# A change to a kernel

A Trainium2 kernel in raw Bass. Each change is traced through the code before it is run; then its result is given, and at the end why.

## The inputs

From the reference program:

~~~python
D_MODEL = 1024
BATCH = 1
SEQ = 1024
DEPTH = 2
CHUNK = 64
N_MIXERS = 3
HEAD_DIM = 64
ROPE_THETA = 10000.0
NORM_EPS = 1e-6
SWA_HEADS = D_MODEL // HEAD_DIM
SWA_KV_HEADS = SWA_HEADS // 8
SWA_GROUP = SWA_HEADS // SWA_KV_HEADS
SWA_WINDOW = 128
SWA_WINDOW_CHUNKS = SWA_WINDOW // CHUNK
SWA_KEYS = SWA_WINDOW_CHUNKS * CHUNK
SWA_Q_WIDTH = SWA_HEADS * HEAD_DIM
SWA_KV_WIDTH = SWA_KV_HEADS * HEAD_DIM
GMLP_BLOCK = 128
GMLP_WIDTH = 2 * D_MODEL
GMLP_GROUPS = 8
GMLP_GROUP_WIDTH = GMLP_WIDTH // GMLP_GROUPS
SB_HEADS = D_MODEL // HEAD_DIM
SB_BLOCK = 128
MLP_HIDDEN = 4 * D_MODEL
N_SWA_LAYERS = (DEPTH + N_MIXERS - 1) // N_MIXERS
N_GMLP_LAYERS = (DEPTH + N_MIXERS - 2) // N_MIXERS
N_SB_LAYERS = (DEPTH + N_MIXERS - 3) // N_MIXERS
MAX_POS_OFFSET = 4096
kernel_name = 'hybrid_chunk_causal_swa_gmlp_stickbreaking_trunk'
~~~

The reference program's inputs, by name, type and shape:

~~~text
x: float32 [1, 1024, 1024]
c: float32 [1, 1024]
positions: int32 [1, 1024]
norm1_gain: float32 [2, 1024]
norm2_gain: float32 [2, 1024]
mod_w: float32 [2, 1024, 6144]
mod_b: float32 [2, 6144]
swa_w_qkv: float32 [1, 1024, 1280]
swa_q_gain: float32 [1, 64]
swa_k_gain: float32 [1, 64]
swa_sinks: float32 [1, 16]
swa_w_o: float32 [1, 1024, 1024]
gmlp_w_uv: float32 [1, 1024, 4096]
gmlp_v_gain: float32 [1, 2048]
gmlp_w_s: float32 [1, 8, 128, 128]
gmlp_s_bias: float32 [1, 8, 128]
gmlp_w_o: float32 [1, 2048, 1024]
sb_w_qkv: float32 [0, 1024, 3072]
sb_w_o: float32 [0, 1024, 1024]
mlp_w1: float32 [2, 1024, 4096]
mlp_w2: float32 [2, 4096, 1024]
~~~

## The kernel

This version passes the check below. Parts that the changes do not touch are left out, as marked.

~~~python
import concourse.bass as bass
from concourse import mybir
from contextlib import ExitStack
D = 1024
S = 1024
P = 128
KC = D // P
HALF = 512
HEADS, KV, HD = 16, 2, 64
GROUP = HEADS // KV
CHUNK = 64
NCH = S // CHUNK
PAD = CHUNK
# ... lines 14 to 22 left out
PI = 3.1415925
TWO_PI = 6.283185307179586
LAG = 3
# ... lines 26 to 31 stand in the diff
U_MLP = [U_WO + 2 * KC, 0]
U_GV = U_MLP[0] + MLP_UNITS + KC
U_GU = U_GV + VCH
# ... lines 35 to 48 left out
SECOND = [U_WO + KC, U_GV - KC, U_MLP[1] - KC]
# ... lines 50 to 55 left out
def build(nc, x_in, c_in, pos_in, weights, mod_w, cols, mats, ws_in, bias_in, q_dram, v_dram, out):
# ... lines 57 to 61 left out
    with ctx:
        def sb(name, shape, dt=f32, where=ctx):
            return where.enter_context(nc.sbuf_tensor(name, shape, dt))
        def sem(name):
            return ctx.enter_context(nc.semaphore(name))
# ... lines 67 to 78 left out
        root = sb("root", [P, 4 * KC])
# ... lines 80 to 84 left out
        h_hi = sb("h_hi", [P, KC, S], f32r)
        h_lo = sb("h_lo", [P, KC, S], f32r)
        with ExitStack() as attn:
            kf = sb("kf", [P, PAD + S], f32, attn)
            vt = sb("vt", [P, PAD + S], f32, attn)
# ... lines 90 to 101 stand in the diff
        with ExitStack() as late:
            mod_late = sb("mod_late", [P, 2 * KC, S], where=late)
        with ExitStack() as gv:
# ... lines 105 to 123 left out
        pp = [ctx.enter_context(nc.psum_tensor(f"pp{i}", [P, S], f32)) for i in range(4)]
# ... lines 125 to 138 left out
        evac = [sem("evac0"), sem("evac1")]
# ... lines 140 to 146 left out
        mt_used = sem("mt_used")
# ... lines 148 to 154 left out
        q_rc, q_rb, q_bc, q_cs = sem("q_rc"), sem("q_rb"), sem("q_bc"), sem("q_cs")
        k_swap, k_roped, kf_in = sem("k_swap"), sem("k_roped"), sem("kf_in")
        q_turned = sem("q_turned")
# ... lines 158 to 164 stand in the diff
        pv_mm, o_hi, o_lo = (sem(n) for n in ("pv_mm", "o_hi", "o_lo"))
        sinks_in = sem("sinks_in")
        relu, hd_hi, hid = sem("relu"), sem("hd_hi"), sem("hid")
# ... lines 168 to 191 left out
        def score_tile(t):
            return (pp[0], pp[3])[t % 2][:, :].rearrange("p (a c) -> p a c", a=2)[:, :, 0:2 * (P + 1)].rearrange(
                "p a (b k) -> p a b k", b=2)
        def copied_by_vector(t):
            return t % 4 == 0
        def out_tokens(tile, u):
            quarter, n = u // (NCH // 2), 2 * (u % (NCH // 2))
# ... lines 199 to 224 left out
        def _(sp):
            sp.dma_start(cond[:, 0, :], c_in).then_inc(c_ld, 16)
            sp.dma_start(colt[:, :], cols).then_inc(const_in, 16)
            sp.dma_start(ones[:, :], mats[:, 1, :]).then_inc(const_in, 16)
            sp.dma_start(ident[:, :], mats[:, 0, :]).then_inc(const_in, 16)
            sp.dma_start(qa[:, 0, :].bitcast(i32), pos_in).then_inc(pos_s, 16)
            for i in range(4):
                sp.dma_start(x[:, 2 * i:2 * i + 2, :], x_in[:, 2 * i:2 * i + 2, :]).then_inc(x_ld[i], 16)
            for q in range(2 * KC):
                if q == KC:
                    for s in range(2):
                        sp.dma_start(w_raw[:, s, :, :], weights[(KC, 0)[s]]).then_inc(raw_in[s], 16)
                sp.dma_start(mod_first[:, q, :], mod_w[q]).then_inc(mf_in[q], 16)
            def load_block(pair, s, skip=0):
                sp.wait_ge(lo_done, pair * 2 + (s - 1))
                sp.dma_start(w_raw[:, s, :, :], weights[pair * 2 + (s + skip)]).then_inc(raw_in[s], 16)
            def load_down(layer, g, h, q):
                s = 1 - q % 2
                if q < 2:
                    sp.wait_ge(lo_done, mlp_pair(layer, g, h) * 2 + (4 + q))
                else:
                    sp.wait_ge(d_lo, phase(layer, g, h, 4 * DOWN_PAIRS, 4 * (q - 1) + 1))
                sp.dma_start(w_raw[:, s, :, :].rearrange("p (m c) f -> p m c f", m=2),
                             weights[bass.ds(g * 16 + (W_MLP[layer] + KC + 2 * q), 2), :, 4 * h:4 * h + 4, :]
                             .rearrange("m p c f -> p m c f")).then_inc(d_in[s], 16)
            def load_up(layer, g, h, r):
# ... lines 251 to 253 left out
                if r == 2:
                    sp.wait_ge(d_lo, phase(layer, g, h, 4 * DOWN_PAIRS, 1))
                elif r == 5:
                    sp.wait_ge(d_lo, phase(layer, g, h, 4 * DOWN_PAIRS, 4 * 3 + 1))
                else:
                    sp.wait_ge(lo_done, pair * 2 + (s - 1))
                sp.dma_start(w_raw[:, s, :, :],
                             weights[g * 16 + (W_MLP[layer] + n + KC * (n // KC))]).then_inc(raw_in[s], 16)
            def load_mlp(layer):
                sp.wait_ge(lo_done, U_MLP[layer] + 1)
                with sp.Fori(0, FAST) as g:
# ... lines 265 to 270 left out
                sp.wait_ge(d_lo, phase(layer, FAST, 0, 4 * DOWN_PAIRS, 1))
            def save_q(j):
                sp.wait_ge(q_cs, 2 * j + 2)
                for i in range(4):
                    head = 4 * (j // 2) + i
                    for part, src in ((0, oa), (1, ob)):
                        sp.dma_start(q_dram[:, j % 2, 32 * part:32 * part + 32, head, :].rearrange("n d t -> d n t"),
                                     src[32 * i:32 * i + 32, 1 - j % 2, :].rearrange("d (n t) -> d n t", t=CHUNK)).then_inc(q_out[j], 16)
            def load_query(u):
# ... lines 280 to 289 stand in the diff
            load_query(8)
            load_block(4, 1)
# ... lines 292 to 305 stand in the diff
            for t in range(NCH, STEPS):
                load_q(t)
            def load_blocks(first, last, skip):
                with sp.Fori(first, last) as pair:
# ... lines 310 to 319 left out
            for n in range(KC):
                sp.wait_ge(evac[n % 2], (UNITS - KC + n) // 2 + 1)
                sp.dma_start(out[n], x[:, n, :]).then_inc(saved, 16)
            sp.wait_ge(saved, 16 * KC)
        @block.gpsimd
        def _(pool):
            def split_lo(pair, s):
                pool.wait_ge(hi_done, pair * 2 + (s + 1))
                nc.gpsimd.tensor_tensor(out=w_lo[:, s, :, :], in0=w_raw[:, s, :, :],
                                        in1=w_hi[:, s, :, :].bitcast(f32), op=ALU.subtract).then_inc(lo_done, 1)
            nc.gpsimd.memset(kf[:, 0:PAD], 0.0).then_inc(pads, 1)
# ... lines 331 to 339 stand in the diff
                                        in1=small[:, b, 3, :].unsqueeze(2).to_broadcast([P, 4, P]),
                                        op=ALU.mult).then_inc(p_norm, 1)
# ... lines 342 to 347 stand in the diff
                a11, a12, a21, a22 = (raw_part(m, par, s) for m in range(2) for par in range(2))
                s1, s2, s4, s3 = (s_w[:, b, r, :, :] for r in range(4))
                pool.wait_ge(d_in[s], phase(layer, g, h, 32, 16 * (q // 2) + 16))
# ... lines 351 to 361 left out
            def mlp_weights(layer):
                with pool.Fori(0, FAST) as g:
                    for h in range(2):
                        pair = mlp_pair(layer, g, h)
                        split_lo(pair + 1, 0)
                        split_lo(pair + 1, 1)
                        split_lo(pair + 2, 0)
# ... lines 369 to 372 left out
                        split_lo(pair + 2, 1)
            def split_units(first, last):
                pool.wait_ge(lo_done, first * 2)
                with pool.Fori(first, last) as pair:
                    for s in range(2):
                        split_lo(pair, s)
            split_units(U_WO // 2 + 1, SECOND[0] // 2 + 1)
# ... lines 380 to 387 left out
        def _(act):
            def split_hi(pair, s):
                act.wait_ge(raw_in[s], pair * 16 + 16)
                if not static(pair) or pair:
                    act.wait_ge(gemm, pair * 2 + (s - 1))
                nc.scalar.activation(w_hi[:, s, :, :], w_raw[:, s, :, :], ACT.Copy).then_inc(hi_done, 1)
            def load_mod(q, slot):
                if not static(q) or q >= 2:
                    act.wait_ge(mt_used, q - 1)
# ... lines 397 to 412 left out
            def closing(pair0, n):
                def done(i, s, half):
                    pair = i + (pair0 + 4 * half)
                    split_hi(pair + 1, s)
                    act.wait_ge(evac[s], pair + 1)
# ... lines 418 to 438 left out
            nc.scalar.activation(cond[:, 1, :], cond[:, 0, :], ACT.Exp, scale=-1.0).then_inc(cexp, 1)
# ... lines 440 to 451 left out
            def head_roots(c, heads):
# ... lines 453 to 456 left out
                spread = tmp[:, 1, :].rearrange("p (b r h d) -> p b r h d", b=KC, h=heads, d=HD // 2)
                for r in range(4 // heads):
                    ins = nc.scalar.activation(spread[:, :, r, :, :],
                                               inv[:, 0:heads * KC].rearrange("p (b h) -> p b h", h=heads)
                                               .unsqueeze(3).to_broadcast([P, KC, heads, HD // 2]), ACT.Copy)
                ins.then_inc(q_rb, 1)
            def first_half(j):
                act.wait_ge(gemm, U_Q + 2 * j + 1)
                if j >= 2:
                    act.wait_ge(q_turned, j - 1)
                nc.scalar.activation(qa[:, 1 - j % 2, :], pp[1][:, :], ACT.Copy).then_inc(evac[1], 1)
                split_hi(j + 1, 1)
                act.wait_ge(evac[1], j + 1)
# ... lines 470 to 474 left out
            nc.scalar.activation(qa[:, 0, :], pp[0][:, :], ACT.Copy, scale=kgain).then_inc(evac[0], 1)
            split_hi(1, 0)
            act.wait_ge(evac[0], 1)
# ... lines 478 to 486 left out
            for j in range(4):
                slot = 1 - j % 2
                act.wait_ge(gemm, U_Q + 2 * j + 2)
                nc.scalar.activation(qb[:, slot, :], pp[0][:, :], ACT.Copy).then_inc(evac[0], 1)
                act.wait_ge(q_bc, j + 1)
                act.wait_ge(evac[0], j + 2)
                nc.scalar.activation(tmp[:, 1, :], qb[:, slot, :], ACT.Square).then_inc(q_sq, 1)
                split_hi(j + 2, 0)
                if j == 0:
                    act.wait_ge(k_roped, 2)
                    for g in range(KV):
                        for part in range(2):
                            act.dma_start(kf[64 * g + 32 * part:64 * g + 32 * part + 32, PAD:],
                                          oa[64 * part + 32 * g:64 * part + 32 * g + 32, 0, :]).then_inc(kf_in, 16)
                if j < 3:
                    load_mod(4 * j + 4, 0)
                    load_mod(4 * j + 5, 1)
                head_roots(j + 1, 4)
                if j < 3:
# ... lines 506 to 515 stand in the diff
            def exps(t):
                b = t % 4
                lo = PAD if t % NCH == 0 else 0
                sc = score_tile(t)
# ... lines 520 to 522 left out
                for r in range(4):
                    ins = nc.scalar.activation(pr[:, b, r, lo:], sc[:, r // 2, r % 2, lo:], ACT.Exp,
# ... lines 525 to 530 left out
                nc.scalar.activation(pt[:, t % 2, :], pp[1][:, columns_of(t % 2)], ACT.Copy).then_inc(p_cp[t % 2], 1)
            def out_high(u):
                act.wait_ge(pv_mm, u * 2 + 2)
                nc.scalar.activation(out_tokens(h_hi, u), out_bank(u), ACT.Copy).then_inc(o_hi, 1)
# ... lines 535 to 544 stand in the diff
                        act.wait_ge(gemm, (i + pair0) * 2 + (s + 1))
                        split_hi(i + (pair0 + 1), s)
            act.wait_ge(o_lo, NCH)
# ... lines 548 to 550 left out
            closing(U_WO // 2, 1)
# ... lines 552 to 572 left out
            def odd_high(layer, g, h, i):
                act.wait_ge(c_quad, pair_of(layer, g, h, i) * 2 + 2)
                act.wait_ge(evac[1], mlp_pair(layer, g, h) + (i + 1))
# ... lines 576 to 580 left out
            def mlp(layer):
# ... lines 582 to 585 left out
                with act.Fori(0, FAST) as g:
                    for h in range(2):
# ... lines 588 to 591 left out
                        split_hi(pair + 1, 0)
# ... lines 593 to 616 left out
                def up(i, s, tile):
# ... lines 618 to 626 left out
                    act.wait_ge(evac[s], pair + 1)
# ... lines 628 to 642 left out
            def v_unit(i, s):
# ... lines 644 to 649 left out
                nc.scalar.activation(tmp[:, s, :], pp[s][:, :], ACT.Gelu).then_inc(evac[s], 1)
# ... lines 651 to 680 left out
            for kb in range(2):
# ... lines 682 to 694 left out
                def gated(i, s, first=False, load=True):
# ... lines 696 to 703 left out
                    nc.scalar.activation(u_t[:, :], pp[s][:, :], ACT.Gelu).then_inc(evac[s], 1)
# ... lines 705 to 717 left out
        def _(dve):
# ... lines 719 to 728 left out
            def scale_add(tile, k, counter):
                V.scalar_tensor_tensor(out=mod_acc[:, :], in0=tile, scalar=cond[:, 2, bass.ds(k, 1)],
                                       in1=mod_acc[:, :], op0=ALU.mult, op1=ALU.add).then_inc(counter, 1)
            def mod_step(q, k, slot, loads):
                dve.wait_ge(mt_in[slot], loads * 16)
                if not static(q) or q:
                    dve.wait_ge(mt_used, q)
                scale_add(mod_t[:, slot, :], k, mt_used)
            def mod_part(part, tile=None):
                dve.wait_ge(mod_mm, part + 1)
                V.memset(mod_acc[:, :], 0.0).then_inc(acc_zero, 1)
                dve.wait_ge(acc_zero, part)
                V.tensor_reduce(out=col_sum[:, :], in_=(pp[3] if tile is None else tile)[:, :].rearrange("p (k c) -> p k c", c=P),
                                axis=X, op=ALU.add).then_inc(col_summed, 1)
                dve.wait_ge(col_summed, part + 1)
                V.tensor_tensor(out=mod[:, bass.ds(part, 1), :].rearrange("p a k -> p (a k)"),
                                in0=col_sum[:, :], in1=colt[:, bass.ds(part * KC + 4 * KC, KC)],
                                op=ALU.add).then_inc(mod_done, 1)
# ... lines 747 to 755 left out
            def norm(n):
                gains(n)
                dve.wait_ge(bc_done, 2)
                def scaled(k, s):
                    if not static(k) or k >= 2:
                        dve.wait_ge(h_done, k + (KC * n - 1))
                    V.scalar_tensor_tensor(out=tmp[:, s, :], in0=x[:, bass.ds(k, 1), :].rearrange("p a s -> p (a s)"),
                                           scalar=amp[:, n, bass.ds(k, 1)], in1=pp[2][:, :],
                                           op0=ALU.mult, op1=ALU.mult).then_inc(t_done, 1)
# ... lines 765 to 779 left out
            def closing(pair0, n, gate, late=False, first=None):
                def residual_half(i, s, half):
# ... lines 782 to 784 left out
                    V.scalar_tensor_tensor(out=xn, in0=pp[s][:, columns_of(half)], scalar=mod[:, gate, bass.ds(i * 2 + s, 1)],
                                           in1=xn, op0=ALU.mult, op1=ALU.add).then_inc(evac[s], 1)
# ... lines 787 to 792 left out
                def split_lo(u):
                    seq = pair0 * 2 + KC + u + 2
                    dve.wait_ge(hi_done, seq + 1)
                    dve.wait_ge(lo_done, seq)
                    V.tensor_tensor(out=w_lo[:, u % 2, :, :], in0=w_raw[:, u % 2, :, :],
                                    in1=w_hi[:, u % 2, :, :].bitcast(f32), op=ALU.subtract).then_inc(lo_done, 1)
# ... lines 799 to 808 left out
                def scaled(k, s, half):
                    if not static(k) or k >= 2:
                        dve.wait_ge(h_done, k + (split_count(n, half, 0) - 2))
                    V.scalar_tensor_tensor(out=tmp[:, s, columns_of(half)],
                                           in0=x[:, bass.ds(k, 1), columns_of(half)].rearrange("p a s -> p (a s)"),
                                           scalar=amp[:, n, bass.ds(k, 1)], in1=pp[2][:, columns_of(half)],
                                           op0=ALU.mult, op1=ALU.mult).then_inc(t_done, 1)
# ... lines 816 to 883 left out
            for part in range(2):
                acc = mod_acc[:, :] if part == 0 else tmp[:, 0, :]
                for k in range(KC):
# ... lines 887 to 890 left out
                    if k == 0:
                        V.tensor_scalar(acc, mod_first[:, q, :], cond[:, 2, 0:1], None, ALU.mult).then_inc(mf_used, 1)
                    else:
                        V.scalar_tensor_tensor(out=acc, in0=mod_first[:, q, :], scalar=cond[:, 2, k:k + 1],
                                               in1=acc, op0=ALU.mult, op1=ALU.add).then_inc(mf_used, 1)
# ... lines 896 to 907 left out
            own(V.tensor_scalar(sin[:, :], cos[:, :], inv_freq, None, ALU.mult))
            own(V.tensor_scalar(cos[:, :], sin[:, :], 1.0 / TWO_PI, MAGIC, ALU.mult, ALU.add))
            own(V.tensor_scalar(cos[:, :], cos[:, :], MAGIC, None, ALU.subtract))
            for part in (TWO_PI_1, TWO_PI_2, TWO_PI_3):
                own(V.scalar_tensor_tensor(out=sin[:, :], in0=cos[:, :], scalar=-part, in1=sin[:, :],
                                           op0=ALU.mult, op1=ALU.add))
            own(V.tensor_scalar(sin[:, :], sin[:, :], -PI, PI, ALU.max, ALU.min))
            own(V.scalar_tensor_tensor(out=cos[:, :], in0=sin[:, :], scalar=-1.0, in1=sin[:, :],
                                       op0=ALU.mult, op1=ALU.max))
            V.tensor_scalar(cos[:, :], cos[:, :], -1.0, PI / 2, ALU.mult, ALU.add).then_inc(angle, 1)
# ... lines 918 to 923 left out
            def head_reciprocals(c, heads):
                dve.wait_ge(q_sd, c + 1)
                V.reciprocal(inv[:, 0:heads * KC], root[:, 0:heads * KC]).then_inc(q_rc, 1)
# ... lines 927 to 930 left out
            own(V.tensor_tensor(out=oa[:, 0, :], in0=qa[:, 0, :], in1=cos[:, :], op=ALU.mult))
            own(V.tensor_tensor(out=qb[:, 0, :], in0=qb[:, 0, :], in1=sin[:, :], op=ALU.mult))
            for r, op in ((slice(0, 64), ALU.subtract), (slice(64, 128), ALU.add)):
                own(V.tensor_tensor(out=oa[r, 0, :], in0=oa[r, 0, :], in1=qb[r, 0, :], op=op))
            dve.wait_ge(q_bc, 1)
            V.tensor_tensor(out=oa[:, 0, :], in0=oa[:, 0, :], in1=pp[2][:, :], op=ALU.mult).then_inc(k_roped, 2)
            mods(2)
            def sinks(t, half):
# ... lines 939 to 951 stand in the diff
                turn(d, b, qgain_b, sin[:, :])
                own(V.tensor_tensor(out=c, in0=c, in1=d, op=ALU.subtract))
                head_reciprocals(j + 1, 4)
                turn(d, b, qgain_b, cos[:, :])
                turn(a, a, qgain_a, sin[:, :])
# ... lines 957 to 974 stand in the diff
                dve.wait_ge(p_exp, t + 1)
                if t >= 4:
                    dve.wait_ge(p_norm, t - 3)
# ... lines 978 to 980 left out
            def maxima(t):
                b = t % 4
                lo = PAD if t % NCH == 0 else 0
                sc = score_tile(t)
                dve.wait_ge(sc_mm, t + 1)
# ... lines 986 to 991 stand in the diff
            def probs_copy(t):
                dve.wait_ge(p_tr, t + 1)
                if t >= 2:
                    dve.wait_ge(pv_mm, t - 1)
                V.tensor_copy(pt[:, t % 2, :], pp[1][:, columns_of(t % 2)]).then_inc(p_cp[t % 2], 1)
            def out_low(u):
                dve.wait_ge(o_hi, u + 1)
                V.tensor_tensor(out=out_tokens(h_lo, u), in0=out_bank(u), in1=out_tokens(h_hi, u).bitcast(f32),
                                op=ALU.subtract).then_inc(o_lo, 1)
            for t in range(STEPS + 4):
                if t in (NCH, NCH + 1):
                    dve.wait_ge(p_exp, t - 1)
# ... lines 1004 to 1009 stand in the diff
                    probs_copy(t - 2)
                if t % 2 and t >= 5:
                    out_low((t - 1) // 2 - 2)
            def residual(pair0, gate):
                with dve.Fori(0, 4) as i:
                    for s in range(2):
                        xn = x[:, bass.ds(i * 2 + s, 1), :].rearrange("p a s -> p (a s)")
                        dve.wait_ge(gemm, (i + pair0) * 2 + (s + 1))
                        V.scalar_tensor_tensor(out=xn, in0=pp[s][:, :], scalar=mod[:, gate, bass.ds(i * 2 + s, 1)],
                                               in1=xn, op0=ALU.mult, op1=ALU.add).then_inc(evac[s], 1)
            own(V.memset(sumsq, 0.0))
            closing(U_WO // 2, 1, GATE1, late=True)
            def quad(layer, g, h, r, half, out, counter):
                s = r % 2
                src = pp[3] if r == 0 else pp[1 - s]
                V.scalar_tensor_tensor(out=out, in0=src[:, columns_of(half)], scalar=0.0, in1=tmp[:, s, columns_of(half)],
                                       op0=ALU.max, op1=ALU.mult).then_inc(counter, 1)
# ... lines 1027 to 1034 left out
            def even_unit(layer, g, h, i):
# ... lines 1036 to 1038 left out
                quad(layer, g, h, 2 * i, 1, tmp[:, 0, columns_of(1)], evac[0])
                dve.wait_ge(c_quad, pair_of(layer, g, h, i) * 2 + 1)
                dve.wait_ge(evac[0], mlp_pair(layer, g, h) + (i + 1))
# ... lines 1042 to 1044 left out
            def odd_unit(layer, g, h, i):
# ... lines 1046 to 1048 left out
                quad(layer, g, h, 2 * i + 1, 1, f32_of(i, C_B22), evac[1])
                dve.wait_ge(evac[1], mlp_pair(layer, g, h) + (i + 1))
# ... lines 1051 to 1060 left out
            def down_evacuate(layer, g, h, q):
                banks = (pp[q % 2][:, 0:HALF], pp[q % 2][:, HALF:], pp[2][:, columns_of(q % 2)])
                for t in range(PRODUCTS):
# ... lines 1064 to 1068 left out
                    V.scalar_tensor_tensor(out=xn, in0=banks[BANK[t]], scalar=mod[:, 6 * layer + GATE2, 2 * q + m:2 * q + m + 1],
                                           in1=xn, op0=ALU.mult, op1=ALU.add).then_inc(d_ev, 1)
            def mlp(layer):
# ... lines 1072 to 1089 left out
                def up(i, s, tile):
# ... lines 1091 to 1094 left out
                    V.scalar_tensor_tensor(out=tmp[:, s, :], in0=tile[:, :], scalar=0.0, in1=tmp[:, s, :],
                                           op0=ALU.max, op1=ALU.mult).then_inc(evac[s], 1)
# ... lines 1097 to 1132 left out
            V.scalar_tensor_tensor(out=vscale[:, 1, :], in0=vmean[:, :, 0], scalar=-1.0, in1=vscale[:, 0, :],
                                   op0=ALU.mult, op1=ALU.mult).then_inc(v_sc, 1)
# ... lines 1135 to 1142 left out
            for kb in range(2):
                def gated(i, s, more=True):
# ... lines 1145 to 1150 left out
                    V.scalar_tensor_tensor(out=mixed, in0=mixed, scalar=colt[:, bass.ds(c + vgain0, 1)],
                                           in1=bias[:, bass.ds(i, 1), :].to_broadcast([P, KC, P]),
                                           op0=ALU.mult, op1=ALU.add).then_inc(s_gain, 1)
                    dve.wait_ge(s_gain, c + 1)
                    dve.wait_ge(evac[s], pair + 1)
                    V.tensor_tensor(out=pp[2][:, :], in0=pp[2][:, :], in1=u_t[:, :], op=ALU.mult).then_inc(t_mul, 1)
# ... lines 1157 to 1173 left out
        def _(pe):
            T = nc.tensor
            def ready(pair, s):
                pe.wait_ge(lo_done, pair * 2 + (s + 1))
                if not static(pair) or pair:
                    pe.wait_ge(evac[s], pair)
# ... lines 1180 to 1188 left out
            def unit(pair, s, hi, lo, chunk_ready=None, hooks=None, halves=(0, 1), tile=None):
                ready(pair, s)
                for k in range(KC):
                    if chunk_ready:
                        pe.wait_ge(chunk_ready[0], chunk_ready[1] + k)
                    last = products(s, k, hi, lo, halves, tile)
                    if hooks and k in hooks:
                        hooks[k]()
                last.then_inc(gemm, 1)
            def normed_pair(pair):
                ready(pair, 0)
                ready(pair, 1)
                for k in range(KC + LAG):
                    if k < KC:
                        pe.wait_ge(h_done, k + 1)
                        last = products(0, k, h_hi, h_lo)
                        if k == KC - 1:
                            last.then_inc(gemm, 1)
                    if k >= LAG:
                        last = products(1, k - LAG, h_hi, h_lo)
                last.then_inc(gemm, 1)
            def closing(pair0, hi, lo, n, chunk_ready=None, after=None, columns=None, first=None, begun=False):
# ... lines 1211 to 1226 left out
                if columns:
                    pe.wait_ge(o_lo, NCH)
# ... lines 1229 to 1235 left out
            def opening_pair(pair, n, tiles=(None, None)):
                for s in range(2):
                    if tiles[0] is None:
                        ready(pair, s)
                    else:
                        pe.wait_ge(lo_done, pair * 2 + (s + 1))
                        if s == 1:
                            pe.wait_ge(evac[0], pair)
# ... lines 1244 to 1251 left out
                for k in range(KC + LAG):
# ... lines 1253 to 1257 left out
                    if k >= LAG:
                        last = products(1, k - LAG, h_hi, h_lo, (1,), tiles[1])
                last.then_inc(gemm, 1)
                if n == 1:
                    mod_columns(5, mf_used, 4 * KC, tile=pp[2])
            def mod_columns(part, counter, count, acc=None, tile=None):
                pe.wait_ge(counter, count)
                if part is not None:
                    pe.wait_ge(mod_done, part)
                acc = mod_acc[:, :] if acc is None else acc
                for k in range(KC):
                    last = T.transpose((pp[3] if tile is None else tile)[:, P * k:P * k + P], acc[:, P * k:P * k + P],
                                       ident[:, :])
                last.then_inc(mod_mm, 1)
            def token_sums(heads, select, counter):
                for b in range(KC):
                    last = T.matmul(pp[2][:, heads * b:heads * b + heads], tmp[:, 0, P * b:P * b + P], select,
                                    start=True, stop=True)
                last.then_inc(counter, 1)
            def spread(counter):
                for b in range(KC):
                    last = T.transpose(pp[2][:, P * b:P * b + P], tmp[:, 1, P * b:P * b + P], ident[:, :])
                last.then_inc(counter, 1)
            def token_squares(n, half):
                pe.wait_ge(ss_done, squares(n, half))
                for b in range(4):
                    last = T.matmul(pp[2][:, HALF * half + b:HALF * half + b + 1],
# ... lines 1285 to 1287 left out
            def spread_norm(n, half):
                pe.wait_ge(rb_done, 2 * n + half + 1)
                for b in range(4 * half, 4 * half + 4):
                    last = T.transpose(pp[2][:, P * b:P * b + P], mod_t[:, 0, P * b:P * b + P], ident[:, :])
# ... lines 1292 to 1295 left out
            mod_columns(0, mf_used, KC)
            for half in range(2):
                spread_norm(0, half)
            mod_columns(1, mf_used, 2 * KC, tmp[:, 0, :])
            def head_squares(c):
                if c == 0:
                    pe.wait_ge(q_sq, 1)
                else:
                    pe.wait_ge(q_sum, c)
                if c == 1:
                    pe.wait_ge(k_roped, 2)
                elif c:
                    pe.wait_ge(q_cs, 2 * (c - 1))
                token_sums(*((4, sel_q) if c else (KV, sel_k)), q_ss)
# ... lines 1310 to 1340 stand in the diff
                    pe.wait_ge(p_cp[t % 2], t // 2)
                for r in range(4):
                    at = HALF * (t % 2) + P * r
                    last = T.transpose(pp[1][:, at:at + P], pr[:, t % 4, r, 0:P], ident[:, :])
                last.then_inc(p_tr, 1)
            def mix(t):
# ... lines 1347 to 1350 left out
                at = HALF * (u % 2) + 2 * P * (t % 2)
                for g in range(KV):
                    rows = slice(HD * g, HD * g + HD)
# ... lines 1354 to 1364 stand in the diff
                for r in range(4):
                    n = 4 * j + r
                    last = T.transpose(pp[1][:, HALF * (j % 2) + P * r:HALF * (j % 2) + P * r + P],
# ... lines 1368 to 1377 stand in the diff
                    turn(t - 2)
                if t == STEPS - 1:
                    ready(U_WO // 2, 0)
                    pe.wait_ge(p_exp, STEPS - 1)
                    pe.wait_ge(o_lo, 3 * NCH // 4)
                if t >= STEPS - 1:
                    first = 2 * (t - (STEPS - 1))
                    for k in range(first, first + 2):
                        last = products(0, k, h_hi, h_lo, (0,))
                    if t == STEPS + 2:
                        last.then_inc(gemm, 1)
            pe.wait_ge(p_cp[0], STEPS // 2)
            closing(U_WO // 2, h_hi, h_lo, 1, begun=True, columns=lambda: mod_columns(4, mf_used, 3 * KC))
            def h_units(pair0, first, count=4):
                with pe.Fori(first, count) as i:
                    for s in range(2):
                        unit(i + pair0, s, h_hi, h_lo)
            def hid_units(pair0, hid0, after=None, close=None, hooks=None):
                if close:
                    closing(pair0, hid_hi, hid_lo, close, (hid, hid0 + 1), after, first=hooks)
                    return
                unit(pair0, 0, hid_hi, hid_lo, (hid, hid0 + 1), hooks=hooks)
                if after:
                    after()
                unit(pair0, 1, hid_hi, hid_lo)
                with pe.Fori(1, 4) as i:
                    for s in range(2):
                        unit(i + pair0, s, hid_hi, hid_lo)
            LOW_EVENT = {C_B11: 1, C_B21: 2, C_B22: 2, C_T1: 3, C_T3: 3, C_T2: 4, C_T4: 4}
            def down_products(layer, g, h, q):
                banks = (pp[q % 2][:, 0:HALF], pp[q % 2][:, HALF:], pp[2][:, columns_of(q % 2)])
                for t in range(PRODUCTS):
# ... lines 1410 to 1414 left out
                    if t == 0 and q < 2:
                        pe.wait_ge(evac[1 - q], mlp_pair(layer, g, h) + 2)
# ... lines 1417 to 1422 left out
                    for i in range(2):
                        slot, k = (1, 2 * t + i) if t < 4 else (0, 2 * (t - 4) + i)
                        for w, r in ((w_hi, c_hi), (w_hi, c_lo), (w_lo, c_hi)):
                            last = T.matmul(banks[BANK[t]], w[:, slot, k, :], r[:, i, OPERAND[t], :],
# ... lines 1427 to 1429 left out
            def mlp(layer):
# ... lines 1431 to 1435 left out
                with pe.Fori(0, FAST) as g:
                    for h in range(2):
# ... lines 1438 to 1440 left out
                        unit(pair + 2, 0, h_hi, h_lo, tile=pp[3],
                             hooks={5: lambda: gate_columns(g)} if h and layer == 0 else None)
# ... lines 1443 to 1452 left out
            def v_turn(c, s, pair):
                pe.wait_ge(evac[s], pair + 1)
# ... lines 1455 to 1485 left out
            for kb in range(2):
# ... lines 1487 to 1491 left out
                with pe.Fori(1, 4) as i:
                    for s in range(2):
                        unit(kb * KC + i + U_GU // 2, s, h_hi, h_lo,
                             hooks={4: lambda: blend(kb * KC + i * 2 + (s - 1), 1 - s, kb, i + (s - 1))})
                hid_units(kb * KC + (U_GU // 2 + 4), kb * KC + HID_G, close=3 if kb else None,
                          hooks={2: lambda: blend(kb * KC + 7, 1, kb, 3)})
            mlp(1)
def kernel(x, c, positions, norm1_gain, norm2_gain, mod_w, mod_b, swa_w_qkv, swa_q_gain, swa_k_gain,
# ... lines 1500 to 1531 left out
    sinks = np.repeat(f["sinks"][0].reshape(KV * 4, 2).T, CHUNK, axis=0)
# ... lines 1533 to 1553 left out
    q_dram = nc.dram_tensor("q_dram", (NCH, KV, HD, GROUP, CHUNK), mybir.dt.float32, kind="Internal").ap()
    v_dram = nc.dram_tensor("v_dram", (VCH, P, S), mybir.dt.float32, kind="Internal").ap()
    out = nc.dram_tensor("out", (KC, P, S), mybir.dt.float32, kind="ExternalOutput").ap()
    build(nc, q_dram=q_dram, v_dram=v_dram, out=out, **dram)
    got = run_bass_kernel_spmd(nc, [arrays], core_ids=[0]).results[0]["out"]
    return np.ascontiguousarray(got.reshape(D, S).T)[None]
~~~

## The check

Each version is built for the chip and then run in the instruction-level simulator with its race detector on. The run must end, and the outputs must be finite and agree with the reference within bounds. A version can fail by a data race, a semaphore race, a deadlock, NaN or inf, wrong values, a read of memory that it has not written, or a refusal by the build. The simulator fills memory that was never written with NaN and refuses most reads of bytes that still belong to an earlier tile. The race detector takes semaphore waits and drains, with what follows from them, as order. Queue order serves between TensorE's matmuls and transposes, except in the row-tile case below; on another engine it does not order a compute instruction's write after an earlier compute instruction's read, whatever the distance. It also counts as data races, when nothing orders them, two engines on one PSUM bank and 32-partition quadrant, reads included; two matmuls from different row tiles of one tiling mode into one bank and quadrant; and two Pool instructions in which different Q7 cores both read or both write the same 16 partitions, the cores being counted from each operand's start partition. A wait on an engine's compute instruction covers its earlier compute instructions. Most reads of SBUF or PSUM bytes last written under another tensor's name are refused, padding included.

## Change 1, to the kernel above

~~~diff
--- before.py
+++ after.py
@@ -26,6 +26,7 @@
 U_K, U_Q, U_V = 0, 1, KC + 1
 Q_ORDER = (0, 2, 1, 3)
 STEPS = 2 * NCH
+QSLOTS = 6
 U_WO = KC + 2
 FAST = MLP_GROUPS - 1
 MLP_UNITS = KC * FAST + 2 * KC
@@ -90,12 +91,12 @@
             v_s = sb("v_s", [P, NCH, P], f32, attn)
             oa = sb("oa", [P, 2, S], f32, attn)
             ob = sb("ob", [P, 2, S], f32, attn)
+            qf = sb("qf", [P, QSLOTS, 2 * P], f32, attn)
             with ExitStack() as rope:
                 cos = sb("cos", [P, S], f32, rope)
                 sin = sb("sin", [P, S], f32, rope)
                 qa = sb("qa", [P, 2, S], f32, rope)
                 qb = sb("qb", [P, 2, S], f32, rope)
-            qf = sb("qf", [P, 4, 2 * P], f32, attn)
             pr = sb("pr", [P, 4, 4, P + 1], f32, attn)
             pt = sb("pt", [P, 2, HALF], f32, attn)
             small = sb("small", [P, 4, 4, 4], f32, attn)
@@ -158,7 +159,7 @@
         q_out = [sem(f"q_out{j}") for j in range(4)]
         pads = sem("pads")
         v_tr, v_cp = sem("v_tr"), sem("v_cp")
-        qf_in = [sem(f"qf_in{i}") for i in range(4)]
+        qf_in = [sem(f"qf_in{i}") for i in range(QSLOTS)]
         sc_mm, p_max, p_exp, p_tot = sem("sc_mm"), sem("p_max"), sem("p_exp"), sem("p_tot")
         p_sum, p_norm, p_tr = sem("p_sum"), sem("p_norm"), sem("p_tr")
         p_cp = [sem("p_cp0"), sem("p_cp1")]
@@ -280,10 +281,11 @@
                 j, half = (u - U_Q) // 2, (u - U_Q) % 2
                 load_block(u // 2, u % 2, 2 * Q_ORDER[j] + half - u)
             def load_q(t):
-                if t >= 4:
-                    sp.wait_ge(sc_mm, t - 3)
+                if t >= QSLOTS:
+                    sp.wait_ge(sc_mm, t - (QSLOTS - 1))
                 heads = slice(4 * (t // NCH), 4 * (t // NCH) + 4)
-                sp.dma_start(qf[:, t % 4, :], q_dram[t % NCH, :, :, heads, :].rearrange("g d h t -> (g d) (h t)")).then_inc(qf_in[t % 4], 16)
+                sp.dma_start(qf[:, t % QSLOTS, :],
+                             q_dram[t % NCH, :, :, heads, :].rearrange("g d h t -> (g d) (h t)")).then_inc(qf_in[t % QSLOTS], 16)
             for u in range(2, 8):
                 load_query(u)
             save_q(0)
@@ -292,14 +294,13 @@
             save_q(1)
             for s in range(2):
                 load_block(5, s)
-            save_q(2)
             for j in range(2):
                 sp.wait_ge(q_out[j], 16 * 8)
-            sp.wait_ge(q_turned, 4)
-            for t in range(4):
+            for t in range(QSLOTS):
                 load_q(t)
+            save_q(2)
             save_q(3)
-            for t in range(4, NCH):
+            for t in range(QSLOTS, NCH):
                 load_q(t)
             for j in range(2, 4):
                 sp.wait_ge(q_out[j], 16 * 8)
@@ -331,9 +332,10 @@
             nc.gpsimd.memset(vt[:, 0:PAD], 0.0).then_inc(d_lo, 1)
             pool.wait_ge(pads, 1)
             pool.wait_ge(d_lo, 1)
-            with pool.Fori(0, U_WO // 2 + 1) as pair:
+            with pool.Fori(0, U_WO // 2) as pair:
                 for s in range(2):
                     split_lo(pair, s)
+            split_lo(U_WO // 2, 0)
             def normalise(t, b):
                 pool.wait_ge(p_sum, t + 1)
                 nc.gpsimd.tensor_tensor(out=pr[:, b, :, 0:P], in0=pr[:, b, :, 0:P],
@@ -342,6 +344,7 @@
             with pool.Fori(0, NCH // 2) as m:
                 for b in range(4):
                     normalise(m * 4 + b, b)
+            split_lo(U_WO // 2, 1)
             def down_sums(layer, g, h, q):
                 s, b = 1 - q % 2, q % 2
                 base = phase(layer, g, h, 4 * DOWN_PAIRS, 4 * q)
@@ -506,10 +509,10 @@
                     load_mod(4 * j + 6, 0)
                     load_mod(4 * j + 7, 1)
                     first_half(j + 1)
+            nc.scalar.activation(root[:, 0:1], root[:, 0:1], ACT.Exp)
             act.wait_ge(gemm, U_V + 1)
             nc.scalar.activation(vt[:, PAD:], pp[1][:, :], ACT.Copy).then_inc(evac[1], 1)
-            split_hi(5, 1)
-            for j in range(4):
+            def values(j):
                 act.wait_ge(v_tr, j + 1)
                 nc.scalar.activation(v_s[:, 4 * j:4 * j + 4, :],
                                      pp[1][:, columns_of(j % 2)].rearrange("p (n c) -> p n c", n=4), ACT.Copy).then_inc(v_cp, 1)
@@ -535,10 +538,15 @@
             for t in range(STEPS + 3):
                 if t < STEPS:
                     exps(t)
+                if t < 2:
+                    values(2 * t)
+                    values(2 * t + 1)
                 if 2 <= t < STEPS + 2 and not copied_by_vector(t - 2):
                     probs_copy(t - 2)
                 if t % 2 == 0 and t >= 4:
                     out_high(t // 2 - 2)
+                if t == STEPS - 1:
+                    split_hi(U_WO // 2, 1)
             def residual(pair0, count=4):
                 with act.Fori(0, count) as i:
                     for s in range(2):
@@ -939,13 +947,25 @@
                 V.tensor_copy(score_tile(t)[:, :, :, P:P + 1],
                               colt[:, sink0:sink0 + 8].rearrange("p (g a r k) -> p g a r k", g=KV, a=2, k=1)[:, :, half, :, :]
                               ).then_inc(sinks_in, 1)
+            def normed(j):
+                dve.wait_ge(q_turned, j + 1)
+                dve.wait_ge(q_bc, j + 2)
+                for part in (oa, ob):
+                    V.tensor_tensor(out=part[:, 1 - j % 2, :], in0=part[:, 1 - j % 2, :], in1=pp[2][:, :],
+                                    op=ALU.mult).then_inc(q_cs, 1)
             for j in range(4):
                 slot = 1 - j % 2
                 a, b, c, d = (t[:, slot, :] for t in (qa, qb, oa, ob))
                 def turn(out, src, gain, by):
                     own(V.scalar_tensor_tensor(out=out, in0=src, scalar=gain, in1=by, op0=ALU.mult, op1=ALU.mult))
+                if j == 3:
+                    mod_part(3)
                 dve.wait_ge(q_sq, 2 * j + 3)
                 V.tensor_tensor(out=tmp[:, 0, :], in0=tmp[:, 0, :], in1=tmp[:, 1, :], op=ALU.add).then_inc(q_sum, 1)
+                if j == 3:
+                    dve.wait_ge(evac[0], U_WO // 2)
+                    for t in range(2):
+                        sinks(t, 0)
                 if j:
                     dve.wait_ge(*((kf_in, 16 * 4) if j == 1 else (q_out[j - 2], 16 * 8)))
                 turn(c, a, qgain_a, cos[:, :])
@@ -957,18 +977,10 @@
                 V.tensor_tensor(out=d, in0=d, in1=a, op=ALU.add).then_inc(q_turned, 1)
                 if j == 1:
                     mod_part(2)
-                if j == 3:
-                    mod_part(3)
-                    dve.wait_ge(evac[0], U_WO // 2)
-                    for t in range(2):
-                        sinks(t, 0)
                 if j < 3:
                     mods(2)
-                dve.wait_ge(q_turned, j + 1)
-                dve.wait_ge(q_bc, j + 2)
-                V.tensor_tensor(out=c, in0=c, in1=pp[2][:, :], op=ALU.mult).then_inc(q_cs, 1)
-                V.tensor_tensor(out=d, in0=d, in1=pp[2][:, :], op=ALU.mult).then_inc(q_cs, 1)
                 if j < 3:
+                    normed(j)
                     mods(2)
             def sums(t):
                 b = t % 4
@@ -986,6 +998,8 @@
                 if lo:
                     if t:
                         dve.wait_ge(p_tr, t - 3)
+                    else:
+                        dve.wait_ge(q_turned, 4)
                     V.memset(pr[:, b, :, 0:lo], 0.0)
                 V.tensor_reduce(out=small[:, b, 0, :].rearrange("p (a b) -> p a b", a=2), in_=sc[:, :, :, lo:], axis=X,
                                 op=ALU.max, negate=True).then_inc(p_max, 1)
@@ -1004,6 +1018,8 @@
                     sinks(t, 1)
                 if t < STEPS:
                     maxima(t)
+                if t == 1:
+                    normed(3)
                 if 1 <= t < STEPS + 1:
                     sums(t - 1)
                 if 2 <= t < STEPS + 2 and copied_by_vector(t - 2):
@@ -1310,31 +1326,35 @@
             def head_spread(c):
                 pe.wait_ge(q_rb, c + 1)
                 spread(q_bc)
-            normed_pair(0)
-            unit(1, 0, h_hi, h_lo, hooks={3: lambda: head_squares(0)})
-            unit(1, 1, h_hi, h_lo, hooks={1: lambda: head_spread(0), 4: lambda: head_squares(1)})
-            for j in range(3):
-                unit(2 + j, 0, h_hi, h_lo, hooks={2: lambda: head_spread(j + 1)})
-                hooks = {4: lambda: head_squares(j + 2)}
-                if j == 0:
-                    hooks[2] = lambda: mod_columns(2, mt_used, KC)
-                if j == 2:
-                    hooks[2] = lambda: mod_columns(3, mt_used, 2 * KC)
-                unit(2 + j, 1, h_hi, h_lo, hooks=hooks)
-            head_spread(4)
             def scores(t):
-                pe.wait_ge(qf_in[t % 4], (t // 4) * 16 + 16)
+                pe.wait_ge(qf_in[t % QSLOTS], (t // QSLOTS) * 16 + 16)
                 if t >= 2:
                     pe.wait_ge(p_exp, t - 1)
+                if t == 0:
+                    pe.wait_ge(kf_in, 16 * 4)
+                    pe.wait_ge(pads, 1)
                 if t in (0, 1, NCH, NCH + 1):
                     pe.wait_ge(sinks_in, 2 * (t // NCH) + t % NCH + 1)
                 keys = slice(CHUNK * (t % NCH), CHUNK * (t % NCH) + P)
                 for r in range(2):
                     for g in range(KV):
                         rows = slice(HD * g, HD * g + HD)
-                        last = T.matmul(score_tile(t)[:, g, r, 0:P], qf[rows, t % 4, P * r:P * r + P], kf[rows, keys],
+                        last = T.matmul(score_tile(t)[:, g, r, 0:P], qf[rows, t % QSLOTS, P * r:P * r + P], kf[rows, keys],
                                         start=True, stop=True)
                 last.then_inc(sc_mm, 1)
+            normed_pair(0)
+            unit(1, 0, h_hi, h_lo, hooks={3: lambda: head_squares(0)})
+            unit(1, 1, h_hi, h_lo, hooks={1: lambda: head_spread(0), 4: lambda: head_squares(1)})
+            for j in range(3):
+                hooks = {2: lambda: head_spread(j + 1)}
+                if j == 2:
+                    hooks[7] = lambda: mod_columns(3, mt_used, 2 * KC)
+                unit(2 + j, 0, h_hi, h_lo, hooks=hooks)
+                hooks = {4: lambda: head_squares(j + 2)}
+                if j == 0:
+                    hooks[2] = lambda: mod_columns(2, mt_used, KC)
+                unit(2 + j, 1, h_hi, h_lo, hooks=hooks)
+            head_spread(4)
             def turn(t):
                 pe.wait_ge(p_norm, t + 1)
                 if t >= 2:
@@ -1354,11 +1374,8 @@
                     last = T.matmul(pp[2][rows, at:at + 2 * P], v_s[:, t % NCH, rows], pt[:, t % 2, 2 * P * g:2 * P * g + 2 * P],
                                     start=True, stop=True)
                 last.then_inc(pv_mm, 1)
-            pe.wait_ge(kf_in, 16 * 4)
+            pe.wait_ge(evac[1], U_V // 2 + 1)
             pe.wait_ge(d_lo, 1)
-            pe.wait_ge(pads, 1)
-            scores(0)
-            pe.wait_ge(evac[1], U_V // 2 + 1)
             for j in range(4):
                 if j >= 2:
                     pe.wait_ge(v_cp, j - 1)
@@ -1368,10 +1385,12 @@
                                        vt[:, CHUNK * n:CHUNK * n + P], ident[:, :])
                 last.then_inc(v_tr, 1)
             for t in range(STEPS + 3):
-                if t + 1 < STEPS:
+                if 1 <= t < STEPS - 1:
                     scores(t + 1)
                 if t == 2:
                     pe.wait_ge(v_cp, 4)
+                if t == 3:
+                    pe.wait_ge(q_cs, 8)
                 if 3 <= t < STEPS + 3:
                     mix(t - 3)
                 if 2 <= t < STEPS + 2:
~~~

### Trace

**Step 1. Hunks in order.**
- `QSLOTS = 6` is added.
- `qf` grows from 4 to 6 slots and moves ahead of the `rope` stack. Then `pr`, `pt` and `small` take the bytes where `cos`, `sin`, `qa`, `qb` lay.
- `qf_in` becomes six semaphores.
- SP `load_q` waits and indexes by 6.
- SP order becomes loads 0..5, `save_q(2)`, `save_q(3)`, loads 6..15. The wait `q_turned >= 4` goes.
- Pool splits pairs 0..4, then (5,0). (5,1) follows the `normalise` loop.
- ACT gains an Exp on `root[:, 0:1]`. `split_hi(5, 1)` moves to t = 31. The value copies become `values(j)`, called after `exps(0)` and `exps(1)`.
- DVE gains `normed(j)`. `mod_part(3)` and `sinks(t, 0)` move earlier in trip j = 3. `normed(3)` moves to t = 1 of the attention loop.
- `maxima(0)` gains `q_turned >= 4`.
- PE: `scores` is defined earlier and takes the `kf_in` and `pads` waits for t = 0. `mod_columns(3)` moves to hook 7 of unit (4,0).
- PE: the standalone `scores(0)` goes. The loop calls `scores(t + 1)` only for `1 <= t < STEPS - 1`. A wait `q_cs >= 8` comes at t = 3.

**Step 2. The new home of `qf`.** Six slots of 256 fp32 take 6144 B against 4096 B before, a growth of 2 KiB. The total cannot be formed because many allocations are left out. `qf` no longer overlays the rope tiles, so the dropped SP wait on `q_turned` has no rope tile to guard. For slot reuse, `load_q(6)` writes slot 0 and waits `sc_mm >= 1`, which is the end of `scores(0)`. `load_q(31)` writes slot 1 and waits `sc_mm >= 26`, which is the end of `scores(25)`, also slot 1. On the reading side, `scores(6)` waits `qf_in[0] >= 32`. These numbers fit, provided each `scores` trip exists.

**Step 3. New overlay of `pr` on the rope tiles.** `pr` takes 4·4·129·4 = 8256 B, so it covers `cos`, `sin` and the first bytes of `qa`. Its first writer is the memset in `maxima(0)`. That now waits `q_turned >= 4`, the increment on the last rope operation of trip 3. `normed(3)` uses `oa`, `ob` and `pp[2]` only. The overlay is ordered.

**Step 4. SP order.** Could the loads issued before `save_q(2)` block it? `load_q(0..5)` carry no `sc_mm` wait, and the two `q_out` waits concern saves already issued. `save_q(3)` waits `q_cs >= 8`, which `normed(3)` supplies at DVE trip t = 1, after `maxima(0)` and `maxima(1)`. Those need scores 0 and 1, whose loads are already queued. SP is not a cycle by itself.

**Step 5. Weights.** Pool `split_lo(5, 0)` waits `hi_done >= 11`, given by ACT trip j = 3 through `split_hi(5, 0)`. `split_lo(5, 1)` waits `hi_done >= 12`, given at ACT t = 31. The `normalise` loop before it needs `p_sum` up to 32. `sums(31)` follows `exps(31)` and needs no pair 5 work, so no cycle arises here.

**Step 6. `mod_columns(3)` at hook 7.** It waits `mt_used >= 16`. The last DVE steps before it follow `normed(2)`, which waits `q_bc >= 4`. That count comes from `head_spread(3)` at hook 2 of the same unit, earlier in PE order. Some `mods` calls are in left-out lines, but no hook after 7 is needed for the count. `mod_part(3)` then reads `pp[3]` before `sinks` writes there, on the same engine.

**Step 7. ACT Exp on `root`.** The earlier reader is `V.reciprocal`, which increments `q_rc`. Whether ACT waits on it in `head_roots` lies in lines left out, so this is not decided here.

**Step 8. Who runs `scores(0)` and `scores(1)`?** The old calls were the standalone `scores(0)`, and `scores(t + 1)` at t = 0, which gave `scores(1)`. In the new PE stream, `normed_pair(0)` and the units up to (4,1) run with hooks calling `head_squares`, `head_spread` and `mod_columns` only. `head_spread(4)` follows. After the `def`s of `turn` and `mix` come the waits `evac[1] >= 5` and `d_lo >= 1`, then the value transposes. In the loop, t = 0 fails `1 <= t`, t = 1 gives `scores(2)`, and t = 30 gives `scores(31)`. Could an omitted line hold the call? The hunks print the changed PE region whole, and the omitted lines are unchanged from a version whose two calls were the ones removed or cut off. The `if t == 0:` inside `scores` is therefore never taken.

**Step 9. The consequence, by count.**
- PE: transposes j = 0 and 1 raise `v_tr` to 2. At j = 2, PE stops on `pe.wait_ge(v_cp, j - 1)`, that is `v_cp >= 1`.
- ACT: `v_cp` is raised only in `values(j)`, and `values(0)` now stands after `exps(0)`. `exps(0)` exponentiates `score_tile(0)`. Its wait lines are left out, but any wait for the maxima sends it to DVE.
- DVE: `maxima(0)` runs `dve.wait_ge(sc_mm, t + 1)`, that is `sc_mm >= 1`. `sc_mm` is incremented only in `scores`. The first call PE would reach is `scores(2)`, behind the blocked transposes.

If `exps(0)` did not wait at all, PE would go on to `scores(2)`. DVE would then take that increment for tile 0 and the count could not pass 30. `maxima(30)` waits for 31 and would never pass. So DVE is stuck on either reading.

**Step 10. Remaining places.** `pe.wait_ge(q_cs, 8)` at t = 3 guards `pp[2]` against `mix(0)`, and `normed(3)` sits at DVE t = 1. This would be satisfiable with scores present. The `kf_in` and `pads` waits vanish along with the uncalled t = 0 trip, but PE does not reach a `kf` read before it stops.

**Step 11. Weighing.** The missing increments of `sc_mm` hold on every schedule: 30 increments against a wait for 32. The expected stop is PE on `v_cp >= 1`, ACT in `exps(0)` and DVE on `sc_mm >= 1`. No race is established on the printed lines before that point. The forecast is a deadlock at the start of the attention loop.

Verdict before the run: it deadlocks (chance of passing: 3 in 100).

### Result

The version deadlocked.

~~~text
DeadlockException: Deadlock detected!
simulate(): machine quiescent with 34 timeline(s) still parked — deadlock:
  core 0 I-135: parked on SemWait { wait: SyncWait { sync_type: semaphore, id: 157, ant_name: Some("q_cs"), wait_mode: sem_ge_imm, wait_value: Some(8), wait_reg: None }, receive_overhead_ns: 0 }
  core 0 I-1589: parked on SemWait { wait: SyncWait { sync_type: semaphore, id: 176, ant_name: Some("p_max"), wait_mode: sem_ge_imm, wait_value: Some(1), wait_reg: None }, receive_overhead_ns: 8 }
  core 0 I-4243: parked on SemWait { wait: SyncWait { sync_type: semaphore, id: 175, ant_name: Some("sc_mm"), wait_mode: sem_ge_imm, wait_value: Some(1), wait_reg: None }, receive_overhead_ns: 11 }
[cut]
~~~

## Trying a fix

Steps 8 and 9 found it. I-4243 is DVE in `maxima(0)` on `sc_mm` >= 1; I-1589 fits ACT before `exps(0)` on `p_max`, I-135 SP in `save_q(3)` on `q_cs` >= 8. PE must issue `scores(0)` and `scores(1)` before the value transposes; the rest is cut.

~~~diff
--- before.py
+++ after.py
@@ -1356,4 +1356,6 @@
                 unit(2 + j, 1, h_hi, h_lo, hooks=hooks)
             head_spread(4)
+            for t in range(2):
+                scores(t)
             def turn(t):
                 pe.wait_ge(p_norm, t + 1)
~~~

With 32 calls, `sc_mm` reaches 32 and tile numbers match it again. The two new calls wait on `qf_in`, `kf_in`, `pads` and `sinks_in`; their producers need neither `v_cp` nor `normed(3)`. The `sinks_in` waits also cover the earlier reads of `pp[0]` and `pp[3]`. The remaining risk is a race behind the deadlock, in the new `pr` overlay or on `root`, where some lines are left out. Passing is likely. Chance of passing: 88 in 100.

The patched version passed the check.

The run confirms that the deadlock is gone and that no race showed behind it; the patched version was not run on a chip. The patch cures the fault and keeps the change. "must issue `scores(0)` and `scores(1)` before the value transposes" is too strict: `scores(0)` has to precede the j = 2 wait, and `scores(1)` may stand at t = 0 of the loop, under the old guard.

## Why change 1 failed

The deciding rule comes from the code: a `wait_ge` whose semaphore is still below the count it names passes only when increments that do not themselves depend on that wait raise its semaphore to that count. Before the change, the standalone `scores(0)` and the guard `if t + 1 < STEPS:` supplied the first two tiles. A chip would be harmed too, since the Trainium skill's page on debugging hangs names unsatisfiable semaphore waits as a cause of hangs.

The trace in hindsight. The forecast was right. Step 8 decided it by finding no caller for the first two tiles, and step 9 followed the cycle. The counts of steps 2 and 9 hold.

Step 9 left open whether `exps(0)` waits, since those lines are left out; the message, with a wait on `p_max` >= 1, likely settles that doubt. Step 1 goes too far in naming `qb`: `pr`, `pt` and `small` together take 8256 + 4096 + 256 = 12608 B, which end inside `qa`. The Exp on `root` in step 7 rested on left-out lines; the patched version keeps it and passed.

To carry over. When a software-pipelined loop's guard or prologue call changes, list every index the producer is called with, compare the list with every count its consumers wait for, and check that no producer call stands behind a wait that needs it.
